# Column-half split of the first adaptive-modulation rows across PSUM quadrants: the accumulating matmuls, their evacuation and the fold matmuls

A Trainium2 kernel in raw Bass, reviewed for correctness before it was run.

## The reference

~~~python
import jax, jax.numpy as jnp
from jax import lax
import numpy as np
D_MODEL = 2048
BATCH = 1
SEQ = 128
DEPTH = 2
DEC_BATCH = 1
DEC_SEQ = 256
PAST_LEN = 128
GRID_W = 64
HEAD_DIM = 64
ATTN_W = D_MODEL // 2
N_HEADS = ATTN_W // HEAD_DIM
N_KV_HEADS = 4
GQA_GROUP = N_HEADS // N_KV_HEADS
KV_W = N_KV_HEADS * HEAD_DIM
POOL_W = D_MODEL // 4
POOL_WINDOWS = (2, 4, 8, 16)
POOL_GROUPS = len(POOL_WINDOWS)
POOL_GW = POOL_W // POOL_GROUPS
CONV_W = D_MODEL // 4
CONV_K = 31
MIX_W = ATTN_W + POOL_W + CONV_W
IN_W = ATTN_W + 2 * KV_W + POOL_W + 2 * CONV_W
WINDOW = 128
BLOCK = 128
D_FF = 4 * D_MODEL
ROPE_BASE = 10000.0
EPS = 1e-6
NEG = -1e30
kernel_name = 'hybrid_pool_swa_conformer_flow_step'
def rms_norm(x, g):
    xf = x.astype(jnp.float32)
    y = xf * lax.rsqrt(jnp.mean(xf * xf, axis=-1, keepdims=True) + EPS)
    return (y * g.astype(jnp.float32)).astype(x.dtype)
def layer_norm(x, g, b):
    xf = x.astype(jnp.float32)
    mu = jnp.mean(xf, axis=-1, keepdims=True)
    var = jnp.mean(jnp.square(xf - mu), axis=-1, keepdims=True)
    y = (xf - mu) * lax.rsqrt(var + EPS)
    return (y * g.astype(jnp.float32) + b.astype(jnp.float32)).astype(x.dtype)
def rope_2d(x, rows):
    half = HEAD_DIM // 2
    quarter = half // 2
    inv_freq = 1.0 / (ROPE_BASE ** (jnp.arange(quarter, dtype=jnp.float32) / quarter))
    row_pos = jnp.repeat(jnp.arange(rows, dtype=jnp.float32), GRID_W)
    col_pos = jnp.tile(jnp.arange(GRID_W, dtype=jnp.float32), rows)
    def rotate(u, pos):
        ang = pos[:, None] * inv_freq[None, :]
        cos = jnp.cos(ang)[None, :, None, :]
        sin = jnp.sin(ang)[None, :, None, :]
        u1, u2 = u[..., :quarter], u[..., quarter:]
        return jnp.concatenate([u1 * cos - u2 * sin, u2 * cos + u1 * sin], axis=-1)
    xf = x.astype(jnp.float32)
    out = jnp.concatenate([rotate(xf[..., :half], row_pos), rotate(xf[..., half:], col_pos)], axis=-1)
    return out.astype(x.dtype)
def sink_softmax(s, sink_b):
    sk = jnp.broadcast_to(sink_b.astype(jnp.float32), s.shape[:-1] + (1,))
    return jax.nn.softmax(jnp.concatenate([s, sk], axis=-1), axis=-1)[..., :-1]
def ctx_attention(q, k, v, sink):
    B, S = q.shape[0], q.shape[1]
    qg = q.reshape(B, S, N_KV_HEADS, GQA_GROUP, HEAD_DIM)
    s = jnp.einsum('bqkgd,bpkd->bkgqp', qg, k).astype(jnp.float32) * (HEAD_DIM ** -0.5)
    p = sink_softmax(s, sink.reshape(1, N_KV_HEADS, GQA_GROUP, 1, 1))
    o = jnp.einsum('bkgqp,bpkd->bqkgd', p.astype(v.dtype), v)
    return o.reshape(B, S, ATTN_W)
def latent_attention(q, k, v, ck, cv, sink):
    B, T = q.shape[0], q.shape[1]
    nb = T // BLOCK
    qb = q.reshape(B, nb, BLOCK, N_KV_HEADS, GQA_GROUP, HEAD_DIM)
    pad = ((0, 0), (BLOCK, BLOCK), (0, 0), (0, 0))
    kp = jnp.pad(k, pad).reshape(B, nb + 2, BLOCK, N_KV_HEADS, HEAD_DIM)
    vp = jnp.pad(v, pad).reshape(B, nb + 2, BLOCK, N_KV_HEADS, HEAD_DIM)
    kw = jnp.concatenate([kp[:, :-2], kp[:, 1:-1], kp[:, 2:]], axis=2)
    vw = jnp.concatenate([vp[:, :-2], vp[:, 1:-1], vp[:, 2:]], axis=2)
    qi = jnp.arange(BLOCK)
    kj = jnp.arange(3 * BLOCK)
    bi = jnp.arange(nb)
    rel = kj[None, :] - BLOCK - qi[:, None]
    kpos = bi[:, None] * BLOCK - BLOCK + kj[None, :]
    valid = (jnp.abs(rel) <= WINDOW)[None] & ((kpos >= 0) & (kpos < T))[:, None, :]
    scale = HEAD_DIM ** -0.5
    s_loc = jnp.einsum('bnqkgd,bnskd->bnkgqs', qb, kw).astype(jnp.float32) * scale
    s_loc = jnp.where(valid[None, :, None, None], s_loc, NEG)
    s_ctx = jnp.einsum('bnqkgd,bpkd->bnkgqp', qb, ck).astype(jnp.float32) * scale
    n_loc = 3 * BLOCK
    p = sink_softmax(jnp.concatenate([s_loc, s_ctx], axis=-1),
                     sink.reshape(1, 1, N_KV_HEADS, GQA_GROUP, 1, 1)).astype(v.dtype)
    o = (jnp.einsum('bnkgqs,bnskd->bnqkgd', p[..., :n_loc], vw)
         + jnp.einsum('bnkgqp,bpkd->bnqkgd', p[..., n_loc:], cv))
    return o.reshape(B, T, ATTN_W)
def pool_mixer(u, w_pool, pool_scale):
    B, S = u.shape[0], u.shape[1]
    uf = u.astype(jnp.float32).reshape(B, S, POOL_GROUPS, POOL_GW)
    cs = jnp.concatenate([jnp.zeros((B, 1, POOL_GROUPS, POOL_GW), jnp.float32),
                          lax.cumsum(uf, axis=1)], axis=1)
    t = jnp.arange(S)
    halfw = jnp.array([w // 2 for w in POOL_WINDOWS])
    wins = jnp.array(POOL_WINDOWS)
    lo = jnp.clip(t[:, None] - halfw[None, :], 0, S)
    hi = jnp.clip(t[:, None] - halfw[None, :] + wins[None, :], 0, S)
    gidx = jnp.arange(POOL_GROUPS)[None, :]
    wsum = cs[:, hi, gidx] - cs[:, lo, gidx]
    mean = wsum / (hi - lo).astype(jnp.float32)[None, :, :, None]
    pooled = (mean - uf).astype(u.dtype)
    y = jnp.einsum('bsgc,gcd->bsgd', pooled, w_pool).reshape(B, S, POOL_W)
    return y * pool_scale
def conv_mixer(u, conv_dw, conv_b, ln_g, ln_b, w_pw):
    a, g = jnp.split(u, 2, axis=-1)
    h = a * jax.nn.sigmoid(g)
    h = lax.conv_general_dilated(h, conv_dw[:, None, :], window_strides=(1,),
                                 padding=[(CONV_K // 2, CONV_K // 2)],
                                 dimension_numbers=('NWC', 'WIO', 'NWC'),
                                 feature_group_count=CONV_W) + conv_b
    h = jax.nn.silu(layer_norm(h, ln_g, ln_b))
    return h @ w_pw
def trunk_layer(x, cvec, ctx_kv, lp):
    mods = jnp.split(jax.nn.silu(cvec) @ lp['w_ada'] + lp['b_ada'], 6, axis=-1)
    sh1, sc1, g1, sh2, sc2, g2 = [m[:, None, :] for m in mods]
    B, S = x.shape[0], x.shape[1]
    h = rms_norm(x, lp['g_pre1']) * (1.0 + sc1) + sh1
    z = h @ lp['w_in']
    o1 = ATTN_W
    o2 = o1 + KV_W
    o3 = o2 + KV_W
    o4 = o3 + POOL_W
    q = z[..., :o1].reshape(B, S, N_HEADS, HEAD_DIM)
    k = z[..., o1:o2].reshape(B, S, N_KV_HEADS, HEAD_DIM)
    v = z[..., o2:o3].reshape(B, S, N_KV_HEADS, HEAD_DIM)
    pu = z[..., o3:o4]
    cu = z[..., o4:]
    if ctx_kv is None:
        attn = ctx_attention(q, k, v, lp['sink'])
        kv_out = (k, v)
    else:
        rows = S // GRID_W
        attn = latent_attention(rope_2d(q, rows), rope_2d(k, rows), v, ctx_kv[0], ctx_kv[1], lp['sink'])
        kv_out = None
    pool = pool_mixer(pu, lp['w_pool'], lp['pool_scale'])
    conv = conv_mixer(cu, lp['conv_dw'], lp['conv_b'], lp['conv_ln_g'], lp['conv_ln_b'], lp['w_conv_pw'])
    mix = jnp.concatenate([attn, pool, conv], axis=-1) @ lp['w_out']
    x = x + g1 * rms_norm(mix, lp['g_post1'])
    h = rms_norm(x, lp['g_pre2']) * (1.0 + sc2) + sh2
    f = jnp.square(jax.nn.relu(h @ lp['w_mlp1'])) @ lp['w_mlp2']
    x = x + g2 * rms_norm(f, lp['g_post2'])
    return x, kv_out
def setup_inputs(seed: int = 0) -> dict:
    key = jax.random.key(seed)
    ks = jax.random.split(key, 24)
    def nrm(k, shape, scale):
        return jax.random.normal(k, shape, jnp.float32) * scale
    return {
        'x_prompt': nrm(ks[0], (BATCH, SEQ, D_MODEL), 1.0),
        'x_sample': nrm(ks[1], (DEC_BATCH, DEC_SEQ, D_MODEL), 1.0),
        'cache_k': nrm(ks[2], (DEC_BATCH, DEPTH, PAST_LEN, N_KV_HEADS, HEAD_DIM), 1.0),
        'cache_v': nrm(ks[3], (DEC_BATCH, DEPTH, PAST_LEN, N_KV_HEADS, HEAD_DIM), 1.0),
        'c': nrm(ks[4], (DEC_BATCH, D_MODEL), 1.0),
        'c_ctx': nrm(ks[5], (D_MODEL,), 1.0),
        'w_ada': nrm(ks[6], (DEPTH, D_MODEL, 6 * D_MODEL), D_MODEL ** -0.5),
        'b_ada': nrm(ks[7], (DEPTH, 6 * D_MODEL), 0.02),
        'g_pre1': 1.0 + nrm(ks[8], (DEPTH, D_MODEL), 0.02),
        'g_post1': 1.0 + nrm(ks[9], (DEPTH, D_MODEL), 0.02),
        'g_pre2': 1.0 + nrm(ks[10], (DEPTH, D_MODEL), 0.02),
        'g_post2': 1.0 + nrm(ks[11], (DEPTH, D_MODEL), 0.02),
        'w_in': nrm(ks[12], (DEPTH, D_MODEL, IN_W), D_MODEL ** -0.5),
        'sink': nrm(ks[13], (DEPTH, N_HEADS), 0.5),
        'w_pool': nrm(ks[14], (DEPTH, POOL_GROUPS, POOL_GW, POOL_GW), POOL_GW ** -0.5),
        'pool_scale': 1.0 + nrm(ks[15], (DEPTH, POOL_W), 0.1),
        'conv_dw': nrm(ks[16], (DEPTH, CONV_K, CONV_W), CONV_K ** -0.5),
        'conv_b': nrm(ks[17], (DEPTH, CONV_W), 0.02),
        'conv_ln_g': 1.0 + nrm(ks[18], (DEPTH, CONV_W), 0.02),
        'conv_ln_b': nrm(ks[19], (DEPTH, CONV_W), 0.02),
        'w_conv_pw': nrm(ks[20], (DEPTH, CONV_W, CONV_W), CONV_W ** -0.5),
        'w_out': nrm(ks[21], (DEPTH, MIX_W, D_MODEL), MIX_W ** -0.5),
        'w_mlp1': nrm(ks[22], (DEPTH, D_MODEL, D_FF), D_MODEL ** -0.5),
        'w_mlp2': nrm(ks[23], (DEPTH, D_FF, D_MODEL), D_FF ** -0.5),
    }
def reference(x_prompt, x_sample, cache_k, cache_v, c, c_ctx, w_ada, b_ada, g_pre1, g_post1,
              g_pre2, g_post2, w_in, sink, w_pool, pool_scale, conv_dw, conv_b, conv_ln_g,
              conv_ln_b, w_conv_pw, w_out, w_mlp1, w_mlp2):
    xp = x_prompt
    xs = x_sample
    cvec_ctx = c_ctx[None, :]
    new_ks = []
    new_vs = []
    for l in range(DEPTH):
        lp = {
            'w_ada': w_ada[l], 'b_ada': b_ada[l],
            'g_pre1': g_pre1[l], 'g_post1': g_post1[l], 'g_pre2': g_pre2[l], 'g_post2': g_post2[l],
            'w_in': w_in[l], 'sink': sink[l], 'w_pool': w_pool[l], 'pool_scale': pool_scale[l],
            'conv_dw': conv_dw[l], 'conv_b': conv_b[l], 'conv_ln_g': conv_ln_g[l],
            'conv_ln_b': conv_ln_b[l], 'w_conv_pw': w_conv_pw[l], 'w_out': w_out[l],
            'w_mlp1': w_mlp1[l], 'w_mlp2': w_mlp2[l],
        }
        xp, (k_l, v_l) = trunk_layer(xp, cvec_ctx, None, lp)
        new_ks.append(k_l)
        new_vs.append(v_l)
        xs, _ = trunk_layer(xs, c, (cache_k[:, l], cache_v[:, l]), lp)
    new_k = jnp.stack(new_ks, axis=1)
    new_v = jnp.stack(new_vs, axis=1)
    return (xp, xs, new_k, new_v)
_drawn_inputs = setup_inputs
def setup_inputs(seed=0):
    import zlib
    import numpy as np
    out = dict(_drawn_inputs(seed))
    spreads = {}
    factors = {'g_pre1': 2.946,
     'g_post1': 4.326,
     'g_pre2': 4.622,
     'g_post2': 4.843,
     'sink': 64.0,
     'conv_b': 7.116,
     'conv_ln_g': 8.0,
     'conv_ln_b': 8.0,
     'cache_k': 8.0,
     'cache_v': 8.0}
    for name, (base, spread) in spreads.items():
        noise = np.random.default_rng([zlib.crc32(name.encode()), seed]).standard_normal(out[name].shape)
        drawn = base * np.exp(spread * noise) if base else spread * noise
        out[name] = __import__('jax').numpy.asarray(drawn.astype(out[name].dtype))
    for name, factor in factors.items():
        out[name] = (out[name] * factor).astype(out[name].dtype)
    return out
~~~

## The kernel before

This version passed the check below.

Parts that the change does not touch are left out, as marked.

~~~python
from contextlib import ExitStack
import concourse.bass as bass
from concourse import mybir
F32 = mybir.dt.float32
F32R = mybir.dt.float32r
ALU = mybir.AluOpType
ACT = mybir.ActivationFunctionType
AX_X = mybir.AxisListType.X
P = 128
D = 2048
DEPTH = 2
CTX, LAT = 128, 256
TOK = CTX + LAT
GROUPS = ((0, 0, CTX), (1, CTX, TOK))
DT = D // P
HD = 64
HEADS, KV_HEADS = 16, 4
D_FF = 4 * D
TAPS = 31
CONV_UNITS = 26
POOL_WINDOWS = (2, 4, 8, 16)
EPS = 1e-6
SCALE = HD ** -0.5
Q0, K0, V0, PU0, CA0, CG0 = 0, 8, 10, 12, 16, 20
SLOTS = 4
UC = 256
CHUNK = 8
CHUNKS = D_FF // P // CHUNK
NC = 512
TT = TOK // P
Q_IN, Q_OUT, Q_MLP = 0, 12, 20
Q_CHUNK = 8
Q_LAYER = Q_MLP + CHUNKS * Q_CHUNK
B_IN, B_MLP = 0, 12
B_CHUNK = 4
B_LAYER = B_MLP + CHUNKS * B_CHUNK
ADA_BLOCKS = 5 * D // UC
ADA_WIDE = 6 * D // NC
MODS_END = (ADA_BLOCKS, ADA_BLOCKS + ADA_WIDE)
SH1, SC1, G1, SH2, SC2, G2 = (DT * i for i in range(6))
ADA_CU, ADA_QKV, ADA_MIX = 16, 18, 26
PARTS = ((0, 4), (4, 7))
WIDE_QUADS = ((1, 2), (3, 4), (6, 7))
WIDE_TURNS = (2, 5, 7)
WIDE_BLOCKS = ({0: ((0, 20, 1), (1, 0, 2), (1, 1, 2)), 4: ((1, 8, 3), (1, 9, 3), (1, 10, 3))},
# ... lines 46 to 52 left out
C_HALF = TAPS // 2
CONV_BLOCK = P + 2 * C_HALF
CONV_PAD = TT * CONV_BLOCK
P_HALF = max(POOL_WINDOWS) // 2
POOL_PAD = P_HALF + CTX + 2 * P_HALF + LAT + P_HALF
POOL_LAT = P_HALF + CTX + 2 * P_HALF
BANK_SUM, BANK_VAR = 4, 5
BANK_ACC, BANK_ADA = 4, 7
ADA_FIRST = (7, 6)
X_BANKS = (4, 5)
PAIRS = 8
ADA_FIRST_BLOCKS = 8
ADA_ASIDE = ADA_FIRST_BLOCKS - 2
MOD = 256
TURN_BANKS = (0, 1, 4, 5)
G_PRE1, G_POST1, G_PRE2, G_POST2 = 0, 16, 32, 48
POOL_S, CONV_B, LN_G, LN_B = 64, 68, 72, 76
ROWS_A = 80
STEPS = [(pair, what) for pair in range(HEADS // 2) for what in range(3)]
LAST = len(STEPS)
AHEAD = 4
ADA_STEPS = 3 * (ADA_BLOCKS - ADA_MIX) // 2
# ... lines 75 to 92 left out
def backbone(nc, x_prompt, x_sample, cache_k, cache_v, c, c_ctx, w_ada, b_ada, g_pre1, g_post1, g_pre2,
# ... lines 94 to 96 left out
    with ctx:
        def sem(name):
            return ctx.enter_context(nc.semaphore(name))
        base = -(-nc.sbuf_base // 32) * 32
        arena_bytes = nc.sbuf_bytes_remaining // 32 * 32 - 32
        ctx.enter_context(nc.sbuf_tensor("arena", [P, arena_bytes // 4], F32))
# ... lines 103 to 121 left out
        hid_lo = at("hid_lo", [CHUNK, TOK], F32R, t_at + 4 * CHUNK * TOK)
        raw = new("raw", [SLOTS, 4, UC])
        w_hi = new("w_hi", [SLOTS, 4, UC], F32R)
        w_lo = new("w_lo", [SLOTS, 4, UC], F32R)
        ada_raw = new("ada_raw", [SLOTS, 4, UC])
        ident = new("ident", [P])
        ones = new("ones", [P])
        fold = new("fold", [32])
        sel = fold[:, 0:2]
        cond = new("cond", [DT, 32])
        folded = cond[:, :, 2:4].rearrange("p n g -> p g n")
        mods = new("mods", [DEPTH, 6 * DT, 2])
        sums_at = top[0]
        ada_sums = new("ada_sums", [2, NC])
        rstd = at("rstd", [TOK], F32, sums_at)
        ada_s = at("ada_s", [UC], F32, sums_at + 4 * TOK)
        masks = at("masks", [2, P], F32, sums_at + 4 * (TOK + UC))
        o_sb = at("o_sb", [2, P], F32, sums_at)
        pa = new("pa", [DEPTH, ROWS_A])
# ... lines 141 to 176 left out
        junk = at("junk", [2, NC], F32, z_at + 4 * 16 * TOK)
        ada_aside = at("ada_aside", [SLOTS, 4, UC], F32, z_at)
        ada_row = at("ada_row", [NC], F32, z_at + 4 * 20 * TOK)
        stats_at = z_at + 4 * (19 * TOK + 256)
        ss_f = at("ss_f", [TT, 4], F32, stats_at)
# ... lines 182 to 191 left out
        ps = ctx.enter_context(nc.psum_tensor("ps", [P, 8, 512], F32))
# ... lines 193 to 204 left out
        x0_squared, x0_var, x0_std, x0_ready = sems("x0_squared x0_var x0_std x0_ready")
        ada_used, ada_copied, ada_turned, mods_ready, sums_flipped, sums_folded = sems(
            "ada_used ada_copied ada_turned mods_ready sums_flipped sums_folded")
        rows_landed, sinks_landed, consts_ready = sems("rows_landed sinks_landed consts_ready")
        prompt_landed, sample_landed = sems("prompt_landed sample_landed")
# ... lines 210 to 230 left out
        def per_token(t, n, lo=0, hi=TOK):
            return t[:, lo:hi].unsqueeze(1).to_broadcast([P, n, hi - lo])
        def wide(w, j):
            return w[:, j % 4, :, :].rearrange("p a b -> p (a b)").rearrange("p (k n) -> p k n", k=2)
        def tokens(t):
            return slice(P * t, P * t + P)
        block = ctx.enter_context(nc.Block())
        @block.sync
        def _(sp):
# ... lines 240 to 243 left out
            def load_wide(j, q, w, layer, row, col, wait=True):
                if wait:
                    sp.wait_ge(lo_ready, 4 * q + j - 3)
                src = w[layer, bass.ds(row, 2 * P), bass.ds(col, NC)].rearrange("(k p) n -> p k n", p=P)
                sp.dma_start(wide(raw, j), src).then_inc(raw_landed[j % 4], 16)
            def load_ada(layer, m, j):
                sp.wait_ge(ada_used, 4 * m + j - 3)
                src = w_ada[layer, 512 * j:512 * j + 512, bass.ds(m * UC, UC)]
                sp.dma_start(ada_raw[:, j, :, :], src.rearrange("(k p) n -> p k n", p=P)).then_inc(ada_landed[j], 16)
            def load_ada_wide(layer, lo, i, b, j):
                sp.wait_ge(ada_used, wide_before(layer, lo, i, 0) * 8 + (4 * (ADA_BLOCKS + b) + j - 3))
                of, begin, step = WIDE_BLOCKS[layer][lo][b // 2]
                src = w_ada[of, 1024 * (b % 2) + 2 * P * j:1024 * (b % 2) + 2 * P * j + 2 * P, bass.ds(i * (step * NC) + begin * NC, NC)]
                sp.dma_start(wide(ada_raw, j), src.rearrange("(k p) n -> p k n", p=P)).then_inc(ada_landed[j], 16)
            def part(w, layer, row, col):
                return w[layer, bass.ds(row, 512), bass.ds(col, UC)].rearrange("(k p) n -> p k n", p=P)
            def load_blocks(layer, w, q, col, ada):
                for j in range(8):
                    load_unit(j, q, part(w, layer, 512 * (j % 4), col + UC * (j // 4)))
                    if ada is not None:
                        load_ada(ada[0], ada[1] + j // 4, j % 4)
# ... lines 265 to 268 left out
            for n in range(ADA_FIRST_BLOCKS):
                for u in range(8):
# ... lines 271 to 279 left out
                    src = w_ada[0, 2 * P * u:2 * P * u + 2 * P, col:col + NC].rearrange("(k p) n -> p k n", p=P)
                    sp.dma_start(wide(ada_aside if aside else ada_raw, u), src).then_inc((aside_landed if aside else ada_landed)[u % 4], 16)
                    if u == 3:
                        load_wide(n % 4, n // 4, w_in, 0, 2 * P * n, CA0 * P, wait=n >= 4)
            for layer in range(DEPTH):
                first = layer == 0
                if first:
                    load_blocks(0, w_in, 2, CA0 * P + 2 * UC, (0, ADA_CU))
                else:
                    with sp.Fori(0, 2) as i:
                        load_blocks(layer, w_in, quad(layer, Q_IN) + i * 2, CA0 * P + i * 2 * UC, None)
                for k, tile in enumerate((PU0, K0)):
                    load_blocks(layer, w_in, quad(layer, Q_IN + 4) + k * 2, tile * P, (0, ADA_QKV + k * 2) if first else None)
                with sp.Fori(0, 2) as i:
                    load_blocks(layer, w_in, quad(layer, Q_IN + 8) + i * 2, i * 2 * UC,
                                (0, ADA_QKV + 4 + i * 2) if first else None)
                def load_out(i, half, j):
# ... lines 297 to 323 left out
                for lo, hi in ((0, 4), (4, CHUNKS)):
                    halves = half_of_quad(layer, lo)
                    with sp.Fori(0, hi - lo) as i:
                        for k in range(Q_CHUNK):
                            q = i * Q_CHUNK + quad(layer, Q_MLP + k + lo * Q_CHUNK)
                            for j in range(4):
                                if k < 4:
                                    load_unit(j, q, part(w_mlp1, layer, 512 * j, i * (CHUNK * P) + (lo * CHUNK * P + UC * k)))
                                else:
                                    load_wide(j, q, w_mlp2, layer, i * (CHUNK * P) + (lo * CHUNK * P + 2 * P * j), NC * (k - 4))
# ... lines 334 to 336 left out
            for t in range(TT):
                for half in range(2):
                    sp.wait_ge(x_updated, 36 + 4 * t + 2 * half + 2)
                    cols = slice(D // 2 * half, D // 2 * half + D // 2)
                    sp.dma_start(outs[t][:, cols], x[:, t, cols]).then_inc(y_stored, 16)
            sp.wait_ge(y_stored, 16 * 2 * TT)
        @block.gpsimd
        def _(pool):
            chain = Chain(pool, pool_chain)
            nc.gpsimd.memset(ones[:, :], 1.0).then_inc(consts_ready, 1)
            nc.gpsimd.memset(cond[:, :, :], 0.0).then_inc(consts_ready, 1)
            chain.link(nc.gpsimd.memset(ident[:, :], 0.0))
            chain.link(nc.gpsimd.memset(fold[:, :], 0.0))
# ... lines 350 to 655 left out
        def _(dve):
# ... lines 657 to 664 left out
            def ada_copy(n):
                dve.wait_ge(ada_used, 4 * n + 4)
                nc.vector.tensor_copy(ada_s[:, :], ps[:, BANK_ADA, 0:UC]).then_inc(ada_copied, 1)
            def ada_mods(layer, m, n):
                dve.wait_ge(ada_turned, n + 1)
# ... lines 670 to 708 left out
            def update_x(r, t):
# ... lines 710 to 712 left out
                for n in range(4):
                    cols = slice(NC * n, NC * n + NC)
                    src = facc[:, place(n), t, :] if n < 3 else gated[:, t, :]
                    nc.vector.scalar_tensor_tensor(out=x[:, t, cols], in0=src, scalar=inv_f[:, t:t + 1], in1=x[:, t, cols],
                                                   op0=ALU.mult, op1=ALU.add).then_inc(x_updated, 1)
            def sum_squares_x(r, t):
# ... lines 719 to 738 left out
            def norm_low(p, t, g):
                dve.wait_ge(norm_hi, 12 * (p - 1) + 4 * t + g + 1)
                kts = slice(4 * g, 4 * g + 4)
                nc.vector.tensor_tensor(h_lo[:, kts, tokens(t)], full[:, kts, tokens(t)], h_hi[:, kts, tokens(t)].bitcast(F32),
                                        ALU.subtract).then_inc(norm_lo, 1)
            def last_quad(r, n):
                return quad(r // 2, Q_OUT + 4 if r % 2 == 0 else Q_MLP + (CHUNKS - 1) * Q_CHUNK + 4) + n
            def close_stage(r, before, layer, k, shift, q, between=None):
                p = r + 1
                for t in range(2):
                    add_f(r, 3, t, before)
                    gate_f(r, 3, t)
                    sum_squares_f(r, t)
                    update_x(r, t)
                    sum_squares_x(r, t)
                    norm_x(p, t)
                add_f(r, 3, 2, before)
                gate_f(r, 3, 2)
                sum_squares_f(r, 2)
                dve.wait_ge(coefs_ready, 2 * r + 2)
                modulate(p, 0, 1, layer, k, shift)
                update_x(r, 2)
                modulate(p, 0, 3, layer, k, shift)
                sum_squares_x(r, 2)
                norm_x(p, 2)
                for g in range(4):
                    norm_low(p, 0, g)
                modulate(p, 1, 1, layer, k, shift)
                norm_low(p, 1, 0)
                modulate(p, 1, 3, layer, k, shift)
                for g in range(1, 4):
                    norm_low(p, 1, g)
                modulate(p, 2, 1, layer, k, shift)
                norm_low(p, 2, 0)
                w_low(0, q)
                modulate(p, 2, 3, layer, k, shift)
                for g in range(1, 4):
                    norm_low(p, 2, g)
                    w_low(g, q)
                if between:
                    between()
            def gain(k, layer, g0):
                return pa[:, layer, g0:g0 + DT].unsqueeze(2).to_broadcast([P, DT, 2])
            def scale_coef(k, layer, sc, g0):
                nc.vector.scalar_tensor_tensor(out=coef[:, k, :, :], in0=mods[:, layer, sc:sc + DT, :], scalar=1.0,
                                               in1=gain(k, layer, g0), op0=ALU.add, op1=ALU.mult).then_inc(coefs_ready, 1)
            def gate_coef(k, layer, g, g0):
                nc.vector.tensor_tensor(coef[:, k, :, :], mods[:, layer, g:g + DT, :], gain(k, layer, g0), ALU.mult).then_inc(coefs_ready, 1)
            dve.wait_ge(c_turned, 1)
            nc.vector.tensor_copy(cond_t[:, 0, :], ps[:, BANK_SUM, 0:2 * DT]).then_inc(cond_raw, 1)
            dve.wait_ge(consts_ready, 3)
            dve.wait_ge(cond_sig, 1)
            for g in range(2):
                last = nc.vector.tensor_tensor(cond[:, :, g], cond_t[:, 0, DT * g:DT * g + DT], cond_t[:, 1, DT * g:DT * g + DT], ALU.mult)
            last.then_inc(cond_ready, 1)
            dve.wait_ge(x0_squared, TT)
            nc.vector.tensor_scalar(sum_x[:, :], ss_x[:, :, 0], 1.0 / D, EPS, ALU.mult, ALU.add).then_inc(x0_var, 1)
            dve.wait_ge(x0_std, 1)
            chain.link(nc.vector.reciprocal(inv_x[:, :], std_x[:, :]))
            for t in range(TT):
                scale_x(0, t, x0_ready)
            dve.wait_ge(rows_turned, 1)
            for layer in range(DEPTH):
                nc.vector.tensor_copy(pa[:, layer, :], ps[:, layer, 0:ROWS_A])
                nc.vector.tensor_copy(pb[:, layer, :], ps[:, layer, 128:224])
                chain.link(nc.vector.tensor_copy(pc[:, layer, :], ps[:, layer, 256:380]))
            dve.wait_ge(sinks_landed, 16)
            chain.link(nc.vector.tensor_scalar(nsinks[:, :, :], sinks[:, :, :], -1.0, None, ALU.mult))
            def rows_copy(n):
                dve.wait_ge(ada_used, 8 * n + 8)
                for b in range(2):
                    nc.vector.tensor_copy(ada_row[:, UC * b:UC * b + UC],
                                          ps[:, ADA_FIRST[n % 2], UC * b:UC * b + UC]).then_inc(ada_copied, 1)
            def rows_mods(n):
                tile = DT * (n % 2) + 4 * (n // 2)
                dve.wait_ge(ada_turned, 2 * n + 2)
                for b in range(2):
                    kts = slice(tile + 2 * b, tile + 2 * b + 2)
                    nc.vector.tensor_tensor(mods[:, 0, kts, :],
                                            ps[:, ADA_FIRST[n % 2], 4 * b:4 * b + 4].rearrange("p (t g) -> p t g", g=2),
                                            pb[:, 0, kts].unsqueeze(2).to_broadcast([P, 2, 2]), ALU.add).then_inc(mods_ready, 1)
            def first_rows(c):
                quad_kts = slice(4 * c, 4 * c + 4)
                if c == 0:
                    dve.wait_ge(x_copied, 12)
                w_low(2 * c % 4, c // 2)
                dve.wait_ge(mods_ready, 4 * c + 4)
                chain.link(nc.vector.scalar_tensor_tensor(
                    out=coef[:, 0, quad_kts, :], in0=mods[:, 0, SC1 + 4 * c:SC1 + 4 * c + 4, :], scalar=1.0,
                    in1=pa[:, 0, G_PRE1 + 4 * c:G_PRE1 + 4 * c + 4].unsqueeze(2).to_broadcast([P, 4, 2]), op0=ALU.add, op1=ALU.mult))
                for kt in range(4 * c, 4 * c + 4):
                    for g, a, b in GROUPS:
                        last = nc.vector.tensor_scalar(full[:, kt, a:b], full[:, kt, a:b], coef[:, 0, kt, g:g + 1],
                                                       mods[:, 0, SH1 + kt, g:g + 1], ALU.mult, ALU.add)
                    if kt % 2:
                        last.then_inc(full_ready, 1)
                for i in (2 * c, 2 * c + 1):
                    kts = slice(2 * i, 2 * i + 2)
                    if i % 2:
                        w_low(i % 4, i // 4)
                    dve.wait_ge(h_hi_ready, i + 1)
                    nc.vector.tensor_tensor(h_lo[:, kts, :], full[:, kts, :], h_hi[:, kts, :].bitcast(F32),
                                            ALU.subtract).then_inc(h_ready, 1)
            for n in range(ADA_FIRST_BLOCKS):
                rows_copy(n)
                rows_mods(n)
                if n % 2:
                    first_rows(n // 2)
            for layer in range(DEPTH):
                first = layer == 0
                if first:
                    for j in range(4):
                        w_low(j, 2)
                    eight_units(2, *ada_pair(0, ADA_CU))
                else:
                    with dve.Fori(0, 2) as i:
                        eight_units(quad(layer, Q_IN) + i * 2)
                dve.wait_ge(sig_ready, layer + 1)
                dve.wait_ge(pads_ready, 4 * (layer + 1))
                for block_, first_token, last_token, offset in ((0, 0, CTX, C_HALF), (1, CTX, CTX + P + C_HALF, C_HALF),
                                                                (2, CTX + P - C_HALF, TOK, 0)):
                    span = slice(first_token, last_token)
                    chain.link(nc.vector.tensor_tensor(glu[:, :, block_, offset:offset + last_token - first_token],
                                                       z[:, CA0:CA0 + 4, span], z[:, CG0:CG0 + 4, span], ALU.mult))
                nc.vector.memset(row_max[:, 0, :], 0.0).then_inc(glu_ready, 1)
                marks = []
                def tap(c):
                    k, t = divmod(c, 4)
                    src, out = glu[:, t, :, k:k + P], conv[:, t, :].rearrange("p (b n) -> p b n", n=P)
                    w = pc[:, layer, c:c + 1]
                    if k:
                        chain.wait(marks[c - 4])
                        op = nc.vector.scalar_tensor_tensor(out=out, in0=src, scalar=w, in1=out, op0=ALU.mult, op1=ALU.add)
                    else:
                        op = nc.vector.tensor_scalar(out, src, w, pa[:, layer, CONV_B + t:CONV_B + t + 1], ALU.mult, ALU.add)
                    marks.append(chain.mark(op))
                    if c == 4 * TAPS - 1:
                        chain.wait(chain.n)
# ... lines 877 to 1035 left out
                def ada_products(lo, i, b, j, mark0):
# ... lines 1037 to 1041 left out
                    for o in range(4):
                        k, g = divmod(o, 2)
                        out, src, by = ada_sums[:, g, :], wide(ada_raw, j)[:, k, :], cond[:, 8 * (b % 2) + 2 * j + k, g:g + 1]
                        if o >= 2:
                            dve.wait_ge(dve_chain, k0 + (o - 1))
# ... lines 1047 to 1123 left out
                else:
# ... lines 1125 to 1129 left out
                    dve.wait_ge(x_updated, 48)
        @block.tensor
        def _(pe):
            def unit(j, q, pair, kt, hi, lo, begin, end):
                pe.wait_ge(lo_ready, 4 * q + (j + 1))
                for k in range(4):
                    for t in range(2):
                        for i, (w, v) in enumerate(((w_hi, hi), (w_hi, lo), (w_lo, hi))):
                            last = nc.tensor.matmul(ps[:, 2 * pair + t, 0:TOK], w[:, j % 4, k, P * t:P * t + P], v[:, kt + k, :],
                                                    start=begin and k == 0 and i == 0, stop=end and k == 3 and i == 2)
                last.then_inc(unit_used, 1)
            def unit_tok(j, q, kt, hi, lo, t, begin, end):
                for k in range(2):
                    for i, (v, w) in enumerate(((hi, w_hi), (lo, w_hi), (hi, w_lo))):
                        last = nc.tensor.matmul(ps[:, BANK_ACC + t, :], v[:, kt + k, tokens(t)], wide(w, j)[:, k, :],
                                                start=begin and k == 0 and i == 0, stop=end and k == 1 and i == 2)
                return last
# ... lines 1147 to 1155 left out
            def gates(r, n, k):
                if n >= 2:
                    pe.wait_ge(gate_done, 12 * r + 3 * (n - 2) + 3)
                for g in range(2):
                    for i in range(4):
                        last = nc.tensor.matmul(ps[:, 2 * (n % 2) + g, P * i:P * i + P],
                                                coef[:, k, 4 * n + i, g:g + 1].to_broadcast([P, P]), ident[:, :], start=True, stop=True)
                last.then_inc(gate_ready, 1)
# ... lines 1164 to 1171 left out
                            gates(r, n, k)
                        unit_all(j, q + n, kt0 + 2 * j, hi, lo, (lambda t, n=n: free(n, t)), f_done)
                        if beside:
                            beside(n, j)
                gates(r, 3, k)
                for t in range(TT):
                    free(3, t)
                    for j in range(4):
                        if t == 0:
                            pe.wait_ge(lo_ready, 4 * (q + 3) + (j + 1))
                        last = unit_tok(j, q + 3, kt0 + 2 * j, hi, lo, t, j == 0, j == 3)
                        if t == 2:
                            last.then_inc(unit_used, 1)
                        if beside and t == 0 and j == 1:
                            beside(3, 0)
                    if t < 2:
                        last.then_inc(f_done, 1)
            def keep_warm(n, bank):
                for i in range(n):
                    nc.tensor.matmul(ps[:, bank, :], ident[:, :], cond[:, :, :].rearrange("p a b -> p (a b)"), start=True, stop=True)
            def turn_x(p, after=None):
                for t in range(TT):
                    for g in range(4):
                        pe.wait_ge(xn_ready, 6 * (p - 1) + 2 * t + g // 2 + 1)
                        if t == 0:
                            pe.wait_ge(*((gate_done, 12 * (p - 1) + 9) if g < 2 else (f_added, 12 * (p - 1) + 8 + g)))
                        else:
                            pe.wait_ge(full_dve if g % 2 else full_act, 6 * (p - 1) + 2 * (t - 1) + g // 2 + 1)
                        for i in range(4):
                            last = nc.tensor.transpose(ps[:, TURN_BANKS[g], P * i:P * i + P],
                                                       facc[:, place(g), t, P * i:P * i + P], ident[:, :])
                        last.then_inc(xt_ready, 1)
                    if after and t == 1:
                        after()
                    if t == 0:
                        pe.wait_ge(mods_ready, (ADA_BLOCKS, ADA_BLOCKS + ADA_WIDE - 1, ADA_BLOCKS + ADA_WIDE)[p - 1])
                        keep_warm(7, BANK_ADA)
                    else:
                        pe.wait_ge(f_added, 12 * p)
                        keep_warm(5 if t == 1 else 1, BANK_ACC + 2)
            def h_wait(p, j):
                pe.wait_ge(norm_lo, 12 * (p - 1) + 8 + j + 1)
            def ada_unit(n, j):
                pe.wait_ge(ada_landed[j], 16 * (n + 1 - ADA_ASIDE))
                if j == 0:
                    pe.wait_ge(mods_ready, n)
                for g in range(4):
                    last = nc.tensor.matmul(ps[32 * g:32 * g + 32, BANK_ADA, 0:UC], cond[:, 4 * j + g, :], ada_raw[:, j, g, :],
                                            start=j == 0, stop=j == 3)
                last.then_inc(ada_used, 1)
            def ada_turn(n):
                pe.wait_ge(ada_copied, n + 1)
                pe.wait_ge(mods_ready, n)
                for t in range(2):
                    last = nc.tensor.matmul(ps[:, BANK_ADA, MOD + 2 * t:MOD + 2 * t + 2], ada_s[:, P * t:P * t + P], sel[:, :],
                                            start=True, stop=True)
                last.then_inc(ada_turned, 1)
            def rows_unit(n, u):
                if n >= 2 and u >= 4:
                    pe.wait_ge(aside_landed[u % 4], 16 * (n - 1))
                else:
                    pe.wait_ge(ada_landed[u % 4], 16 * (2 * n + u // 4 + 1 if n < 2 else n + 3))
                if n >= 2 and u == 0:
                    pe.wait_ge(mods_ready, 2 * (n - 1))
                for k in range(2):
                    g = 2 * (u % 2) + k
                    last = nc.tensor.matmul(ps[32 * g:32 * g + 32, ADA_FIRST[n % 2], :], cond[:, 2 * u + k, :],
                                            wide(ada_aside if n >= 2 and u >= 4 else ada_raw, u)[:, k, :], start=u < 2, stop=u >= 6)
                last.then_inc(ada_used, 1)
            def rows_turn(n):
                for b in range(2):
                    pe.wait_ge(ada_copied, 2 * n + 2)
                    for t in (2 * b, 2 * b + 1):
                        last = nc.tensor.matmul(ps[:, ADA_FIRST[n % 2], 2 * t:2 * t + 2], ada_row[:, P * t:P * t + P], sel[:, :],
                                                start=True, stop=True)
                    last.then_inc(ada_turned, 1)
            def ada_beside(m, j):
                if j == 3:
                    ada_turn(m)
                for n, u in {0: ((0, 0), (0, 1)), 1: ((0, 2),), 2: ((0, 3),), 3: (), 4: ((1, 0), (1, 1)),
                             5: ((1, 2),), 6: ((1, 3),), 7: ()}[j]:
                    ada_unit(m + n, u)
                if j == 7:
                    ada_turn(m + 1)
            def turn_sums(block):
                pe.wait_ge(sums_folded, block + 1)
                pe.wait_ge(mods_ready, block + ADA_BLOCKS)
                for r in range(4):
                    last = nc.tensor.matmul(ps[32 * r:32 * r + 32, BANK_ADA, MOD:MOD + 8], fold[:, :],
                                            folded[:, :, :].rearrange("p g (t r) -> p r t g", r=4)[:, r, :, :], start=True, stop=True)
                last.then_inc(ada_turned, 1)
            def two_blocks(q, b, ada=None, ready=None, after=None):
                for j in range(8):
                    if j % 4 == 0 and not (isinstance(b, int) and b + j // 4 <= 1):
                        pe.wait_ge(acc_free, b + (j // 4 - 1))
                    if ready and j < 4:
                        ready(j)
                    unit(j, q, j // 4, 4 * (j % 4), h_hi, h_lo, j % 4 == 0, j % 4 == 3)
                    if ada is not None:
                        ada_beside(ada, j)
                    if after and j in after:
                        after[j]()
            pe.wait_ge(consts_ready, 3)
            pe.wait_ge(c_landed, 32)
            nc.tensor.transpose(ps[:, BANK_SUM, 0:2 * DT], c_rows[0:2 * DT, :], ident[0:2 * DT, 0:2 * DT]).then_inc(c_turned, 1)
            pe.wait_ge(cond_ready, 1)
            def turn_rows():
                pe.wait_ge(rows_landed, 16 * 10 * DEPTH)
                for layer in range(DEPTH):
                    for i, n in enumerate((ROWS_A, 96, 124)):
                        last = nc.tensor.transpose(ps[:, layer, P * i:P * i + n], rows[0:n, 3 * layer + i, :], ident[0:n, 0:n])
                last.then_inc(rows_turned, 1)
            def turn_first_x(g):
                b, j = divmod(g, 4)
                pe.wait_ge(x0_ready, 2 * b + j // 2 + 1)
                if g >= 2:
                    pe.wait_ge(x_copied, g - 1)
                for t in range(4):
                    last = nc.tensor.transpose(ps[:, X_BANKS[g % 2], P * t:P * t + P], facc[:, place(j), b, P * t:P * t + P], ident[:, :])
                last.then_inc(x_turned, 1)
            def unit_rows(u, part):
                if part == 0:
                    pe.wait_ge(lo_ready, u + 1)
                    pe.wait_ge(h_ready, u + 1)
                for k, t in ((part // 2, 2 * (part % 2)), (part // 2, 2 * (part % 2) + 1)):
                    for i, (w, v) in enumerate(((w_hi, h_hi), (w_hi, h_lo), (w_lo, h_hi))):
                        last = nc.tensor.matmul(ps[:, t, 0:TOK], wide(w, u)[:, k, P * t:P * t + P], v[:, 2 * u + k, :],
                                                start=u == 0 and k == 0 and i == 0, stop=u == PAIRS - 1 and k == 1 and i == 2)
                if part == 3:
                    last.then_inc(unit_used, 1)
            for n in range(ADA_FIRST_BLOCKS):
                for u in range(8):
                    rows_unit(n, u)
                    if u == 1 and n:
                        rows_turn(n - 1)
                    if n >= 3 and u % 2 == 0:
                        unit_rows(n - 3, u // 2)
                    if u % 4 == 3 and 2 * n + u // 4 < 3:
                        if n == 0 and u == 3:
# ... lines 1311 to 1321 left out
            for layer in range(DEPTH):
# ... lines 1323 to 1330 left out
                def ln_sums():
                    pe.wait_ge(conv_ready, layer + 1)
                    for t in range(4):
                        last = nc.tensor.matmul(ps[:, BANK_SUM, 0:TOK], ones[:, :], conv[:, t, :], start=t == 0, stop=t == 3)
                    last.then_inc(ln_sum, 1)
                def ln_squares():
                    pe.wait_ge(csq_ready, layer + 1)
                    for t in range(4):
                        last = nc.tensor.matmul(ps[:, BANK_VAR, 0:TOK], ones[:, :], centered_sq[:, t, :], start=t == 0, stop=t == 3)
                    last.then_inc(csq_used, 1)
                two_blocks(quad(layer, Q_IN + 10), blk(layer, B_IN + 10), ADA_QKV + 6 if first else None,
                           after={2: ln_sums, 4: ln_squares})
                pe.wait_ge(lnv_ready, layer + 1)
                for i in range(2):
                    for b in range(3):
                        nc.tensor.transpose(ps[:, 4 + b // 2, 256 * (b % 2) + P * i:256 * (b % 2) + P * i + P],
                                            z[:, V0 + i, P * b:P * b + P], ident[:, :])
                    last = nc.tensor.transpose(ps[:, 5, 256 + P * i:256 + P * i + P], z[:, K0 + i, 0:P], ident[:, :])
                last.then_inc(kv_turned, 1)
                pe.wait_ge(pooled, layer + 1)
                pe.wait_ge(conv_w_landed, 32 * (layer + 1))
                for g in range(4):
                    pe.wait_ge(acc_free, blk(layer, B_MLP) - (1 if g < 2 else 0))
                    nc.tensor.matmul(ps[:, g, 0:TOK], pool_w[:, g, :], z[:, PU0 + g, :], start=True, stop=True).then_inc(pool_mm, 1)
                pe.wait_ge(rope_landed, 48 * (layer + 1))
                pe.wait_ge(mods_ready, ADA_MIX if first else MODS_END[1])
                for i in range(2):
                    last = nc.tensor.transpose(ps[:, 6, P * i:P * i + P], ck[:, P * i:P * i + P], ident[:, :])
                last.then_inc(ck_turned, 1)
                pe.wait_ge(conv_act, layer + 1)
                for t in range(4):
                    pe.wait_ge(pool_done, 4 * layer + t + 1)
                    for k in range(4):
                        last = nc.tensor.matmul(ps[:, t, 0:TOK], pw_w[:, k, P * t:P * t + P], act_in[:, k, :], start=k == 0, stop=k == 3)
                    last.then_inc(pw_ready, 1)
                done = layer * LAST
                def scores(s):
# ... lines 1368 to 1371 left out
                    for e in range(2):
                        half = slice(64 * e, 64 * e + 64)
                        last = nc.tensor.matmul(ps[:, e, 0:b - a], z[half, pair, P * what:P * what + P],
                                                kd[half, pair // 2, a:b], start=True, stop=True)
                    last.then_inc(s_ready, 1)
                def turn(s):
# ... lines 1378 to 1383 left out
                    for kb in range(3 if what else 1):
                        for e in range(2):
                            o = 256 * (kb % 2) + P * e
                            last = nc.tensor.transpose(ps[:, 2 + kb // 2, o:o + P], prob[:, s % 2, e, P * kb:P * kb + P], ident[:, :])
                    last.then_inc(t_ready, 1)
                def mix(s):
# ... lines 1390 to 1395 left out
                    for e in range(2):
                        for i, vb in enumerate(blocks):
                            last = nc.tensor.matmul(ps[64 * e:64 * e + 64, 3, 256:384], vt[:, vb, HD * kv:HD * kv + HD],
                                                    prob_t[:, s % 2, i, P * e:P * e + P], start=i == 0, stop=i == len(blocks) - 1)
                    last.then_inc(o_ready, 1)
# ... lines 1401 to 1506 left out
_INS = ["x_prompt", "x_sample", "cache_k", "cache_v", "c", "c_ctx", "w_ada", "b_ada", "g_pre1", "g_post1", "g_pre2",
        "g_post2", "w_in", "sink", "w_pool", "pool_scale", "conv_dw", "conv_b", "conv_ln_g", "conv_ln_b", "w_conv_pw",
        "w_out", "w_mlp1", "w_mlp2"]
_OUTS = [(1, CTX, D), (1, LAT, D), (1, DEPTH, CTX, KV_HEADS, HD), (1, DEPTH, CTX, KV_HEADS, HD)]
# ... lines 1511 to 1528 left out
def kernel(**inputs):
# ... lines 1530 to 1535 left out
    for name, a in [(n, inputs[n]) for n in _INS] + list(shape_tables().items()):
        a = _np.ascontiguousarray(a)
        arrays[f"in_{name}_dram"] = a
        args.append(nc.dram_tensor(f"in_{name}_dram", a.shape, _mybir.dt.from_np(a.dtype), kind="ExternalInput").ap())
    for i, shape in enumerate(_OUTS):
        args.append(nc.dram_tensor(f"out_{i}_dram", shape, _mybir.dt.float32, kind="ExternalOutput").ap())
# ... lines 1542 to 1545 left out
~~~

## The change

The first eight blocks of layer 0's modulation product use the PE array in four 32-column tiles, each filling one PSUM quadrant. The change gives each quadrant one 256-column half and one parity of the contraction tile, so that every unit issues four independent 256-column matmuls covering all four column tiles. The evacuation then copies only the live half for each pair of quadrants into `ada_row`, and the fold matmul sums two quadrants over 64 partitions instead of four over 128.

~~~diff
--- before.py
+++ after.py
@@ -806,10 +806,10 @@
             chain.link(nc.vector.tensor_scalar(nsinks[:, :, :], sinks[:, :, :], -1.0, None, ALU.mult))
             def rows_copy(n):
                 dve.wait_ge(ada_used, 8 * n + 8)
                 for b in range(2):
-                    nc.vector.tensor_copy(ada_row[:, UC * b:UC * b + UC],
-                                          ps[:, ADA_FIRST[n % 2], UC * b:UC * b + UC]).then_inc(ada_copied, 1)
+                    nc.vector.tensor_copy(ada_row[64 * b:64 * b + 64, 0:UC],
+                                          ps[64 * b:64 * b + 64, ADA_FIRST[n % 2], UC * b:UC * b + UC]).then_inc(ada_copied, 1)
             def rows_mods(n):
                 tile = DT * (n % 2) + 4 * (n // 2)
                 dve.wait_ge(ada_turned, 2 * n + 2)
                 for b in range(2):
@@ -1233,17 +1233,20 @@
                     pe.wait_ge(ada_landed[u % 4], 16 * (2 * n + u // 4 + 1 if n < 2 else n + 3))
                 if n >= 2 and u == 0:
                     pe.wait_ge(mods_ready, 2 * (n - 1))
                 for k in range(2):
-                    g = 2 * (u % 2) + k
-                    last = nc.tensor.matmul(ps[32 * g:32 * g + 32, ADA_FIRST[n % 2], :], cond[:, 2 * u + k, :],
-                                            wide(ada_aside if n >= 2 and u >= 4 else ada_raw, u)[:, k, :], start=u < 2, stop=u >= 6)
+                    for b in range(2):
+                        g, cols = 2 * b + k, slice(UC * b, UC * b + UC)
+                        last = nc.tensor.matmul(ps[32 * g:32 * g + 32, ADA_FIRST[n % 2], cols], cond[:, 2 * u + k, :],
+                                                wide(ada_aside if n >= 2 and u >= 4 else ada_raw, u)[:, k, cols], start=u == 0, stop=u == 7)
                 last.then_inc(ada_used, 1)
             def rows_turn(n):
                 for b in range(2):
                     pe.wait_ge(ada_copied, 2 * n + 2)
-                    for t in (2 * b, 2 * b + 1):
-                        last = nc.tensor.matmul(ps[:, ADA_FIRST[n % 2], 2 * t:2 * t + 2], ada_row[:, P * t:P * t + P], sel[:, :],
+                    rows_b = slice(64 * b, 64 * b + 64)
+                    for t in range(2):
+                        o = 4 * b + 2 * t
+                        last = nc.tensor.matmul(ps[:, ADA_FIRST[n % 2], o:o + 2], ada_row[rows_b, P * t:P * t + P], sel[rows_b, :],
                                                 start=True, stop=True)
                     last.then_inc(ada_turned, 1)
             def ada_beside(m, j):
                 if j == 3:
~~~

## The check

The check is the build for the chip, then a run in the instruction-level simulator with its race detector on. The run must end, and the outputs must be finite and agree with the reference within bounds. The ways it can end:

A. it passes
B. a data race: two accesses to the same memory (SBUF, PSUM or DRAM) that nothing orders, a PSUM bank conflict among them
C. a semaphore race: a wait that different increments can meet, or an increment or clear that is not ordered with a wait and can change what the wait sees
D. deadlock or hang: instructions wait on each other for ever, whether the build finds the cycle, the simulator stops, or the run times out
E. NaN or inf turns up in an output or on the way
F. wrong values: finite, but they differ from the reference by more than the check allows
G. a read of memory that was never written or still holds another tile's data, or an access out of bounds
H. the build refuses the kernel: no space, an operand or instruction that the hardware rules do not allow, or a check of the builder such as low-precision accumulation
I. the chip stops the program with an error

## The review, before the run

**Index algebra.** In `rows_unit`, quadrant `g = 2*b + k` accumulates `cond[:, 2u+k, :]` against columns `256b..256b+255`, for u = 0..7. Quadrants 0 and 1 hold the even and odd contraction tiles of the low half; quadrants 2 and 3 hold those of the high half. All 16 contraction tiles are counted once per half.

`rows_copy` takes partitions `64b..64b+63` and columns `UC*b..`, exactly the region written, into `ada_row[64b.., 0:256]`. `rows_turn` reads `ada_row[rows_b, P*t:P*t+P]` and writes `o = 4*b + 2*t`. That is block column 128*(2b+t), landing where the old `2*t` put it. `rows_mods` still reads `4*b:4*b+4`, so it is unaffected.

**The fold matrix.** Restricting `sel` to 64 rows is right only if each quadrant of `fold` is its own 32-wide identity. Its construction is not shown. `ada_turn` needs row 32r+g to select g for every r, and `turn_sums` uses all 32 columns the same way, so `sel[64:128]` is a valid selector.

**PSUM written-bits.** Each quadrant has one accumulation group, with `start=u == 0` and `stop=u == 7`. The Trainium skill's PSUM page puts the clear at bank × quadrant, so the four starts do not disturb each other. `ada_unit` already uses the same pattern: four quadrants, 256 columns, `start=j == 0`. The unwritten halves, such as quadrant 2 columns 0:256, are never copied. The fold matmuls rewrite columns 0:8 on all partitions before `rows_mods` reads them.

**Uninitialised reads.** `cond` is memset, so the other 30 rows of each quadrant are finite and `sel` zeroes them. `ada_row` columns 256:512 are no longer written, and no visible code reads them.

**Semaphore counts.**
- `ada_used` still rises once per unit, on the last of four matmuls. PE matmuls complete in program order, so it covers all four: 8 per block, 64 in total.
- `ada_copied`, `ada_turned` and `mods_ready` still rise twice per block, reaching 16. Later waits such as `ada_copied, n + 1` from n = 16 are unchanged.

**Reuse.**
- `ada_row`: DVE writes block n+1 only after `rows_mods(n)` waited for `ada_turned, 2 * n + 2`, so block n's fold matmuls have finished reading.
- Bank 7 or 6: `rows_unit(n, 0)` with n >= 2 waits `mods_ready, 2 * (n - 1)`, which covers `rows_mods(n-2)`.
- Bank conflict between PE and DVE: both fold halves wait `ada_copied, 2 * n + 2`, so no fold matmul writes the bank while the second copy reads it.
- The interleaved `unit_rows` uses banks 0–3 and `turn_first_x` uses 4–5.
- `ada_raw` and `ada_aside` refills follow `ada_used`, whose carrier is the last reader.

**Operand rules.** Matmuls with K=64 starting at partition 64 already exist in `scores` (`z[half, ...]`, `kd[half, ...]`). M=32 at partition 96 existed before. The copies start at partitions 0 and 64 on both sides and have one PSUM input.

**Least trusted place.** In `rows_turn`, the b=0 matmuls use array rows 0–63 and the b=1 matmuls use rows 64–127, and both write the same bank on all four quadrants. The wait between them has the same value as the earlier one, so it separates nothing. The PSUM page says different row tiles must not write one bank at once, and that such small outputs may give silently wrong sums on silicon. `scores` puts its two row tiles in banks 0 and 1.

A detector modelling concurrent row tiles could report this as a bank conflict. An instruction-level simulator that completes PE matmuls in program order sees four disjoint two-column writes and correct values. The hazard is real for hardware but is less likely to show in this check.

**Numerics.** fp32 throughout; only the summation order changes.

Chances: A 0.80, B 0.10, C 0.01, D 0.01, E 0.01, F 0.03, G 0.01, H 0.02, I 0.01.

Forecast: A

## The result

The version failed with a data race.

~~~text
PsumBankConflict: PSUM bank conflict (core 0): PE WRITE(ps) and the earlier PE WRITE(ps) both use PSUM bank 7, partitions 0-31, and nothing orders them: the earlier instruction is PE instruction #81 and engine PE is only synchronized with PE instructions through #63. PSUM collision: two Tensor Engine matmuls from different row tiles (stationary operands at SBUF partitions 0 and 64, tiling mode 64x128) write the same PSUM bank quadrant (partitions 0-127 and 0-127) without ordering. The PE array runs different row tiles of one tiling mode concurrently; on trn2 this is NRT error 1004 (PSUM_COLLISION) at 4 or more fp32 columns per matmul and silently wrong sums at 1-2 columns. Order the two with a semaphore wait, or put them on different banks. (neuron-cc's scheduler fences such pairs, in a pass concourse does not run; Tile serializes the accesses to each PSUM bank.)
Prior Instruction I-10757 :  PE Matmult out=[dt.float32@ps_set+3586:[[4096, 128], [1, 2]]] in=[dt.float32@fold_62_set:[[32, 64], [1, 2]], dt.float32@ada_row_102_set+128:[[512, 64], [1, 128]]] start_tensor_calc=True stop_tensor_calc=True tile_size=(64, 128) tile_position=(0, 0)  update:S[ada_turned]++1
Current Instruction I-10759 :  PE Matmult wait:S[ada_copied]>=2 out=[dt.float32@ps_set+3588:[[4096, 128], [1, 2]]] in=[dt.float32@fold_62_set+2048:[[32, 64], [1, 2]], dt.float32@ada_row_102_set+32768:[[512, 64], [1, 128]]] start_tensor_calc=True stop_tensor_calc=True tile_size=(64, 128) tile_position=(64, 0) 
~~~

## The repair

A later version passed the same check. Against the failing version:

~~~diff
--- before.py
+++ after.py
@@ -801,20 +801,21 @@
             for layer in range(DEPTH):
                 nc.vector.tensor_copy(pa[:, layer, :], ps[:, layer, 0:ROWS_A])
                 nc.vector.tensor_copy(pb[:, layer, :], ps[:, layer, 128:224])
                 chain.link(nc.vector.tensor_copy(pc[:, layer, :], ps[:, layer, 256:380]))
             dve.wait_ge(sinks_landed, 16)
             chain.link(nc.vector.tensor_scalar(nsinks[:, :, :], sinks[:, :, :], -1.0, None, ALU.mult))
             def rows_copy(n):
                 dve.wait_ge(ada_used, 8 * n + 8)
                 for b in range(2):
-                    nc.vector.tensor_copy(ada_row[64 * b:64 * b + 64, 0:UC],
-                                          ps[64 * b:64 * b + 64, ADA_FIRST[n % 2], UC * b:UC * b + UC]).then_inc(ada_copied, 1)
+                    half = slice(64 * b, 64 * b + 64)
+                    nc.vector.tensor_copy(ada_row[half, UC * b:UC * b + UC],
+                                          ps[half, ADA_FIRST[n % 2], UC * b:UC * b + UC]).then_inc(ada_copied, 1)
             def rows_mods(n):
                 tile = DT * (n % 2) + 4 * (n // 2)
                 dve.wait_ge(ada_turned, 2 * n + 2)
                 for b in range(2):
                     kts = slice(tile + 2 * b, tile + 2 * b + 2)
                     nc.vector.tensor_tensor(mods[:, 0, kts, :],
                                             ps[:, ADA_FIRST[n % 2], 4 * b:4 * b + 4].rearrange("p (t g) -> p t g", g=2),
                                             pb[:, 0, kts].unsqueeze(2).to_broadcast([P, 2, 2]), ALU.add).then_inc(mods_ready, 1)
             def first_rows(c):
@@ -833,18 +834,19 @@
                     if kt % 2:
                         last.then_inc(full_ready, 1)
                 for i in (2 * c, 2 * c + 1):
                     kts = slice(2 * i, 2 * i + 2)
                     if i % 2:
                         w_low(i % 4, i // 4)
                     dve.wait_ge(h_hi_ready, i + 1)
                     nc.vector.tensor_tensor(h_lo[:, kts, :], full[:, kts, :], h_hi[:, kts, :].bitcast(F32),
                                             ALU.subtract).then_inc(h_ready, 1)
+            chain.link(nc.vector.memset(ada_row[:, :], 0.0))
             for n in range(ADA_FIRST_BLOCKS):
                 rows_copy(n)
                 rows_mods(n)
                 if n % 2:
                     first_rows(n // 2)
             for layer in range(DEPTH):
                 first = layer == 0
                 if first:
                     for j in range(4):
@@ -1236,22 +1238,20 @@
                 for k in range(2):
                     for b in range(2):
                         g, cols = 2 * b + k, slice(UC * b, UC * b + UC)
                         last = nc.tensor.matmul(ps[32 * g:32 * g + 32, ADA_FIRST[n % 2], cols], cond[:, 2 * u + k, :],
                                                 wide(ada_aside if n >= 2 and u >= 4 else ada_raw, u)[:, k, cols], start=u == 0, stop=u == 7)
                 last.then_inc(ada_used, 1)
             def rows_turn(n):
                 for b in range(2):
                     pe.wait_ge(ada_copied, 2 * n + 2)
-                    rows_b = slice(64 * b, 64 * b + 64)
-                    for t in range(2):
-                        o = 4 * b + 2 * t
-                        last = nc.tensor.matmul(ps[:, ADA_FIRST[n % 2], o:o + 2], ada_row[rows_b, P * t:P * t + P], sel[rows_b, :],
+                    for t in (2 * b, 2 * b + 1):
+                        last = nc.tensor.matmul(ps[:, ADA_FIRST[n % 2], 2 * t:2 * t + 2], ada_row[:, P * t:P * t + P], sel[:, :],
                                                 start=True, stop=True)
                     last.then_inc(ada_turned, 1)
             def ada_beside(m, j):
                 if j == 3:
                     ada_turn(m)
                 for n, u in {0: ((0, 0), (0, 1)), 1: ((0, 2),), 2: ((0, 3),), 3: (), 4: ((1, 0), (1, 1)),
                              5: ((1, 2),), 6: ((1, 3),), 7: ()}[j]:
                     ada_unit(m + n, u)
                 if j == 7:
~~~

## Which parts matter

Each of these was run through the same check:

- only the part of the repair at lines 810 to 811 (from `nc.vector.tensor_copy(ada_row[64 * b:64 * b + 64, 0:UC],`) of the failing version: failed with a data race, as before
- only the part of the repair at lines 842 to 842 (from `for n in range(ADA_FIRST_BLOCKS):`) of the failing version: failed with a data race, as before
- only the part of the repair at lines 1245 to 1248 (from `rows_b = slice(64 * b, 64 * b + 64)`) of the failing version: read memory that it had not written, or went out of bounds ("RuntimeError: Attempt to read data for sbuf tensor ada_row_102 (id: 60) accessed memory that's uninitialized")
- the repair without its part at lines 810 to 811 (from `nc.vector.tensor_copy(ada_row[64 * b:64 * b + 64, 0:UC],`) of the failing version: gave wrong values ("output 0 (1, 128, 2048): relative error 8.291e-01 (under 2e-2 is asked for); farthest at (0, 8, 789): 14.19126033782959 for -21.777450561523438 / output 1 (1, 256, 2048): relative error 1.014e+00 (under 2e-2 is asked for); farthest at (0, 169, 1892): 25.276870727539062 for -26.781450271606445 / output 2 (1, 2, 128, 4, 64): relative error 6.577e-01 (under 2e-2 is asked for); farthest at (0, 1, 54, 3, 13): 7.342498779296875 for -4.8555450439453125")
- the repair without its part at lines 842 to 842 (from `for n in range(ADA_FIRST_BLOCKS):`) of the failing version: read memory that it had not written, or went out of bounds ("RuntimeError: Attempt to read data for sbuf tensor ada_row_102 (id: 60) accessed memory that's partially uninitialized")
- the repair without its part at lines 1245 to 1248 (from `rows_b = slice(64 * b, 64 * b + 64)`) of the failing version: failed with a data race, as before

## Why

**The fault.** `rows_turn` was changed from a 128-row contraction to two 64-row contractions. These lines select the rows:

`rows_b = slice(64 * b, 64 * b + 64)`

`ada_row[rows_b, P*t:P*t + P], sel[rows_b, :]` (spacing shortened)

For b=0 the operands start at SBUF partition 0, and for b=1 at partition 64. These are two row tiles of the PE array in 64x128 tiling mode. All four matmuls write `ps[:, ADA_FIRST[n % 2], o:o + 2]`, which is one bank on all 128 partitions, so all four quadrants.

**Reading the message.** Bank 7 starts at fp32 column 7 × 512 = 3584.
- The prior write at 3586 has o = 2, so b=0, t=1. Its `ada_row` offset is 128, its tile position is (0, 0), and it carries the `ada_turned` increment.
- The current write at 3588 has o = 4, so b=1, t=0. Its `ada_row` offset is 32768 = 64 × 512 and its tile position is (64, 0).
- Its wait `S[ada_copied]>=2` is `2 * n + 2` with n = 0, and `ADA_FIRST[0]` is 7. This is `rows_turn(0)`.

**Why nothing orders them.** The only wait between the two halves is `pe.wait_ge(ada_copied, 2 * n + 2)`, with the same value for both. It is met by DVE copies that themselves waited for `ada_used, 8 * n + 8`. That covers PE work up to the end of `rows_unit` for the block, and no fold matmul of that block. The prior write is PE instruction #81, while PE is known complete only through #63. The columns are disjoint, but the rule is per bank and quadrant.

The version before contracted over all 128 partitions of `ada_row` and `sel`, so its fold had no second row tile.

**What the repair does.** The hunk at lines 1245 to 1248 returns to `ada_row[:, P * t:P * t + P], sel[:, :]`, a 128-row contraction. With one row tile there are no concurrent tiles to collide. This is a cure, not a silencing. Without this hunk the race stays, and neither of the other two hunks alone removes it.

The other two hunks do not touch the race. They make the 128-row fold correct while the column split is kept.
- **The copy, lines 810 to 811.** `ada_row[half, UC * b:UC * b + UC]` puts the high half at columns 256:512. Without it both halves share columns 0:256, the fold adds them together and tiles 2 and 3 fold only zeros. That run gave wrong values on the three outputs printed.
- **The memset before the loop.** The copies fill only partitions 0–63 × columns 0:256 and partitions 64–127 × columns 256:512. The 128-row fold also reads the other two corners, which must be zero. Without the memset the run reported "partially uninitialized". One memset serves all eight blocks because the copies never write those corners.

With the fold hunk alone, columns 256:512 were never written, and the run reported "uninitialized".

The split in `rows_unit` survives the repair unchanged, so it is not at fault. Its matmuls differ in column tile and write different quadrants.

**Not settled.** The message names only block 0. The other blocks run the same code, but no run shows them reported. A smaller fix that keeps the 64-row folds would be to make PE wait for `ada_turned` to reach 2n + 1 before the b=1 matmuls, or, where a free bank exists, to give the halves different banks. The message suggests both kinds; not run.

## On a chip

Yes, harm on a chip is likely. The Trainium skill's PSUM page reports that two PE writes from different row tiles of one tiling mode into one bank and quadrant gave silently wrong sums on trn2 at one or two fp32 columns, and error 1004 at four or more. Each fold matmul here writes two columns, so wrong modulation values with no error is the expected outcome; no chip run is shown.

## The review in hindsight

The review found the exact place and the mechanism: two row tiles, one bank, all four quadrants, and a second wait that "separates nothing". It also pointed out that `scores` puts its row tiles in separate banks. It then gave B only 0.10 and chose A.

The step that went wrong is "An instruction-level simulator that completes PE matmuls in program order sees four disjoint two-column writes and correct values." It judged by the values the simulator would compute. The check also runs a race detector, and the letter for a data race names a PSUM bank conflict explicitly. Program order of completion says nothing about whether the detector treats row tiles as concurrent, and the review, which had just allowed that a detector could report the conflict, judged that the less likely case.

Disjoint columns were no defence either. The PSUM page puts the rule at bank × quadrant, and here every quadrant is shared. Once it had established that a documented rule was broken and that the wait between the halves ordered nothing, the forecast should have followed. The remaining checks, on the index algebra, the written-bits of `rows_unit`, the increment counts and the PE-DVE ordering, are not contradicted by the failing run, which stopped in block 0, or by the repair, which keeps the split in `rows_unit`.

## What to carry to other kernels

When a contraction over 128 partitions is cut into pieces at different SBUF start partitions, each piece becomes its own row tile, and row tiles can run concurrently. Check that matmuls from different row tiles of one tiling mode write different PSUM banks or quadrants, or that a wait tied to the first one's completion or an explicit drain stands between them; disjoint columns do not help. A repeated wait on another engine's older work orders nothing between two matmuls. When a fold goes back to all partitions, every corner it reads must be written, with zeros where no data belongs.
